# A change to a kernel

A Trainium2 kernel in Tile. Each change is traced through the code before it is run; then its result is given, and at the end why.

## The inputs

From the reference program:

~~~python
D_MODEL = 1024
BATCH = 1
SEQ = 256
DEPTH = 1
CHUNK = 64
CONV_DIM = D_MODEL
CONV_WIDTH = 31
GLA_HEADS = 4
GLA_DK = D_MODEL // 2
GLA_DV = D_MODEL
GLA_HK = GLA_DK // GLA_HEADS
GLA_HV = GLA_DV // GLA_HEADS
GATE_RANK = 16
GATE_TAU = 16.0
N_GROUPS = 8
EXPERTS_PER_GROUP = 8
N_EXPERTS = N_GROUPS * EXPERTS_PER_GROUP
TOP_K = 2
D_EXPERT = D_MODEL // 2
MOE_BLOCK = 128
LN_EPS = 1e-5
RMS_EPS = 1e-6
DEEPNORM_ALPHA = (2.0 * DEPTH) ** 0.25
DEEPNORM_BETA = (8.0 * DEPTH) ** -0.25
IN_SPLITS = (CONV_DIM, CONV_DIM, GLA_DK, GLA_DK, GLA_DV, GLA_DV, GATE_RANK, D_MODEL, D_MODEL)
D_IN_PROJ = sum(IN_SPLITS)
PLE_DIM = 256
EPS = 1e-6
LRU_WIDTH = 1024
LRU_BLOCKS = 8
LRU_BLOCK = LRU_WIDTH // LRU_BLOCKS
LRU_CONV = 4
LRU_C = 8.0
N_HEADS = 8
HEAD_DIM = 128
N_KV_HEADS = 2
GROUP = N_HEADS // N_KV_HEADS
ATTN_WIDTH = N_HEADS * HEAD_DIM
KV_WIDTH = N_KV_HEADS * HEAD_DIM
IDX_HEADS = 8
IDX_DIM = 64
TOPK_MAX = 256
Q_BLOCK = 128
N_BUCKETS = 32
MAX_DISTANCE = 128
D_FF = 3072
def setup_inputs(seed=0):
    out = dict(first_inputs(seed))
    for name, value in second_inputs(seed + 1).items():
        if name != "x":
            out[name + "_2"] = value
    return out
def setup_inputs(seed=0):
    import zlib
    import numpy as np
    out = dict(_drawn_inputs(seed))
    spreads = {}
    factors = {'b_in': 3.885,
     'conv_b': 3.681,
     'conv_ln_g': 2.86,
     'conv_ln_b': 5.34,
     'b_conv_out': 4.132,
     'b_gate_up': 3.554,
     'gla_norm_g': 3.708,
     'b_router_group': 6.873,
     'b_router_expert': 7.423,
     'lru_conv_b_2': 4.165,
     'lru_ba_2': 64.0,
     'lru_bx_2': 43.147,
     'q_norm_2': 8.0,
     'k_norm_2': 8.0,
     'ffn_conv_b_2': 8.0,
     'ple_norm_2': 7.568}
    for name, (base, spread) in spreads.items():
        noise = np.random.default_rng([zlib.crc32(name.encode()), seed]).standard_normal(out[name].shape)
        drawn = base * np.exp(spread * noise) if base else spread * noise
        out[name] = __import__('jax').numpy.asarray(drawn.astype(out[name].dtype))
    for name, factor in factors.items():
        out[name] = (out[name] * factor).astype(out[name].dtype)
    return out
~~~

## The kernel

This version passes the check below. Parts that the changes do not touch are left out, as marked.

~~~python
import math
from contextlib import ExitStack
import numpy as np
import concourse.bass as bass
import concourse.tile as tile
from concourse import mybir
F32 = mybir.dt.float32
F32R = mybir.dt.float32r
I32 = mybir.dt.int32
U32 = mybir.dt.uint32
AF = mybir.ActivationFunctionType
ALU = mybir.AluOpType
AX = mybir.AxisListType
PSUM = bass.MemoryType.PSUM
T = 256
D = 1024
P = 128
KC = D // P
NT = T // P
# ... lines 20 to 23 left out
N_EXP = 64
CAP = 32
# ... lines 26 to 39 left out
VEC = {}
ROW = {}
CON = {}
# ... lines 43 to 59 left out
NCON = _pack(CON, [("ident", 128), ("sl", 128), ("su", 128), ("cind", 2), ("iota", 64), ("causal", 128), ("buck", 384)])
# ... lines 61 to 65 left out
def consts():
# ... lines 67 to 71 left out
    put("ident", np.eye(P))
# ... lines 73 to 84 left out
def layout(inp):
# ... lines 86 to 109 left out
    wm = np.empty((N_EXP, 6, P, 2, 1024), np.float32)
    wm[:, 0:4, :, :, 0:512] = g["w1"][0].reshape(N_EXP, 4, 2, P, 512).transpose(0, 1, 3, 2, 4)
    wm[:, 0:4, :, :, 512:1024] = g["w3"][0].reshape(N_EXP, 4, 2, P, 512).transpose(0, 1, 3, 2, 4)
    wm[:, 4:6] = g["w2"][0].reshape(N_EXP, 4, P, 2, 512).transpose(0, 3, 2, 1, 4).reshape(N_EXP, 2, P, 2, 1024)
    out["wm"] = wm.reshape(N_EXP, 6, P, 2048)
# ... lines 115 to 142 left out
    row = {
        "b_k": b1("k"), "b_v": b1("v"), "b_out": g["b_out"][0],
        "ln1_g": g["ln1_g"][0], "ln1_b": g["ln1_b"][0],
        "ln2_g": g["ln2_g"][0], "ln2_b": g["ln2_b"][0],
        "mix_norm": g["mix_norm_2"][0], "ffn_norm": g["ffn_norm_2"][0], "ple_norm": g["ple_norm_2"][0],
        "b_rt": np.concatenate([g["b_router_group"][0], g["b_router_expert"][0]]),
# ... lines 149 to 152 left out
def nop():
    pass
class Builder:
    def __init__(self, tc, I, ctx, probe=None):
        self.tc, self.nc, self.I = tc, tc.nc, I
# ... lines 158 to 161 left out
        self.after, self.ready = None, []
        pool = lambda **k: ctx.enter_context(tc.tile_pool(**k))
        self.cpool = pool(name="cpool", bufs=1)
        self.ring = pool(name="ring", bufs=N_RING[0])
# ... lines 166 to 174 left out
    def nm(self, s):
        self.n += 1
        return f"{s}_{self.n}"
    def t(self, pool, shape, tag, dt=F32, bufs=None):
        kw = {} if bufs is None else {"bufs": bufs}
        return pool.tile(shape, dt, tag=tag, name=self.nm(tag), **kw)
    def ps(self):
        return self.t(self.psum, [P, 512], "ps")
    def v(self, name, i=0, n=1):
        o, _ = VEC[name]
        return self.vec[:, o + i:o + i + n]
    def c(self, name):
        o, n = CON[name]
        return self.con[:, o:o + n]
    def row(self, pool, name, tag=None, n=None, bufs=None):
        o, w = ROW[name]
        t = self.t(pool, [P, w], tag or name, bufs=bufs)
        self.nc.sync.dma_start(t, self.I["row"][0:1, o:o + w].to_broadcast([P, w]))
        return t
    def spread_row(self, t, name):
        nc = self.nc
        o, w = ROW[name]
        nc.scalar.dma_start(t[0:1, :], self.I["row"][0:1, o:o + w])
        def part(c):
            ps = self.ps()
            nc.tensor.matmul(ps, self.ones[0:1, :], t[0:1, c:c + 512], start=True, stop=True)
            nc.scalar.copy(t[:, c:c + 512], ps)
        return [lambda c=c: part(c) for c in range(0, w, 512)]
    def load_gain(self, name):
        o, w = ROW[name]
        self.nc.sync.dma_start(self.gain, self.I["row"][0:1, o:o + w].to_broadcast([P, w]))
    def load(self, src, pool=None):
        w = self.t(pool or self.ring, [P, 2048], "w")
        self.nc.sync.dma_start(w, src)
        return w
    def next_w(self):
# ... lines 211 to 213 left out
        return self.load(self.W[self.wi - 1])
    def pump(self, n=None):
        if n is None:
# ... lines 217 to 221 left out
        for _ in range(min(n, len(self.bg))):
            self.bg.pop(0)()
    def split(self, src, shape, pool, tag="hl"):
# ... lines 225 to 228 left out
        for i in range(n):
            ks = slice(i * shape[1] // n, (i + 1) * shape[1] // n)
            nc.scalar.copy(hi[:, ks], src[:, ks])
            with self.tc.issue_after(self.after.ins) if self.after is not None else ExitStack():
# ... lines 233 to 235 left out
    def split_psum(self, hi, lo, ps):
        self.nc.scalar.copy(hi, ps)
        return self.nc.vector.tensor_tensor(lo, ps, hi.bitcast(F32), ALU.subtract)
    def proj_T(self, n, xh, xl, evac, j0=0):
        nc = self.nc
        for j in range(j0, j0 + n):
# ... lines 242 to 244 left out
            for m in range(2):
                o = ps[:, m, :]
                ms = slice(m * P, (m + 1) * P)
# ... lines 248 to 255 left out
    def proj_tok(self, nk, xh, xl, evac):
        nc = self.nc
        pss = [self.ps() for _ in range(NT)]
        for kg in range(nk):
            w = self.next_w().rearrange("p (k c) -> p k c", k=4)
            hi, lo = self.split(w, [P, 4, 512], self.hl)
            for t in range(NT):
                ts = slice(t * P, (t + 1) * P)
# ... lines 264 to 281 left out
    def norm_gain(self, st, t, y, out, g):
# ... lines 283 to 287 left out
        for c in range(2):
            cs = slice(c * 512, (c + 1) * 512)
            r = nc.vector.scalar_tensor_tensor(out[:, cs], y[c], mv[:, 0:1], g[:, cs], ALU.subtract, ALU.mult)
        return rs, r
    def norm_end(self, out, rs, b):
        for c in range(2):
            cs = slice(c * 512, (c + 1) * 512)
            self.nc.vector.scalar_tensor_tensor(out[:, cs], out[:, cs], rs, b[:, cs], ALU.mult, ALU.add)
    def setup(self):
        nc, I = self.nc, self.I
# ... lines 298 to 300 left out
        self.xt = self.t(self.ring, [P, KC, T], "w")
        for h in range(2):
            hs = slice(4 * h, 4 * h + 4)
            nc.sync.dma_start(self.xt[:, hs, :], I["xT"].rearrange("p (k t) -> p k t", k=KC)[:, hs, :])
        w = self.t(self.ring, [P, 2048], "w")
        for h in range(2):
            nc.sync.dma_start(w[:, h * 1024:(h + 1) * 1024], I["w1"][0][:, h * 1024:(h + 1) * 1024])
# ... lines 308 to 310 left out
        nc.sync.dma_start(self.wsm, I["wsm"].rearrange("p (k c) -> p k c", k=KC))
        nc.sync.dma_start(self.vec, I["vec"])
        nc.sync.dma_start(self.con, I["con"])
        nc.sync.dma_start(self.rel, I["rel"])
        o, n = ROW["b_rt"]
        self.b_rt = self.t(cp, [P, n], "b_rt")
        nc.sync.dma_start(self.b_rt[0:1, :], I["row"][0:1, o:o + n])
    def block1(self):
        nc, I, tc = self.nc, self.I, self.tc
        self.W, self.wi = I["w1"], 0
        ident = self.c("ident")
        with ExitStack() as es:
# ... lines 323 to 326 left out
            s = self.s1 = self.moe_ctx.enter_context(tc.tile_pool(name="s1", bufs=5))
            self.g8 = self.moe_ctx.enter_context(tc.tile_pool(name="g8", bufs=4))
# ... lines 329 to 332 left out
            def q4(shape):
                if not rest:
                    w = self.t(self.g8, [P, 2, 1024], "w")
# ... lines 336 to 341 left out
            for h in range(2):
                hs = slice(4 * h, 4 * h + 4)
                nc.scalar.copy(xh[:, hs, :], xtv[:, hs, :])
                nc.vector.tensor_tensor(xl[:, hs, :], xtv[:, hs, :], xh[:, hs, :].bitcast(F32), ALU.subtract)
            gup = self.t(g4, [P, 513], "gup")
            nc.sync.dma_start(gup, I["gup"])
# ... lines 348 to 386 left out
            self.fg += [nop] * 5 + [dec0] + [nop] * 6 + [dec1, nop, dec2, nop, dec3, dec4]
            u = s8([P, 8, T])
            acc = self.t(self.pa, [P, 8, T], "w")
            cw = VEC["conv_w"][0]
            def tap(m, j):
                wj = self.vec[:, cw + m * CW + j:cw + m * CW + j + 1]
                d = CW - 1 - j
                a = acc[:, m, d:]
# ... lines 395 to 431 left out
            for c in range(2):
                cs = slice(c * 512, (c + 1) * 512)
# ... lines 434 to 436 left out
            def state(n):
                t, r = n // 2, (n % 2) * 64
                st = q4([P, 4, 256])
                for hp in range(2):
                    ps = self.ps()
                    for i in range(2):
                        h = 2 * hp + i
                        nc.tensor.matmul(ps[:, i * 256:(i + 1) * 256], kt[r:r + 64, t, h * P:(h + 1) * P],
                                         vt[r:r + 64, t, h * 256:(h + 1) * 256], start=True, stop=True, tile_position=(r, 0))
                    if n == 0:
                        nc.scalar.copy(st[:, 2 * hp:2 * hp + 2, :], ps.rearrange("p (i v) -> p i v", i=2))
                        continue
# ... lines 449 to 453 left out
            def outs(t):
                ssq = self.t(self.small, [P, 4], "ssq")
                for hp in range(2):
                    ps = self.ps()
                    pso[t, hp] = ps
                    for i in range(2):
                        h = 2 * hp + i
                        for b in range(2):
                            n = 2 * t + b
                            nc.tensor.matmul(ps[b * 64:(b + 1) * 64, i * 256:(i + 1) * 256], qt[:, h, n * 64:(n + 1) * 64],
                                             states[n][:, h, :], start=True, stop=True, tile_position=(0, b * 64))
# ... lines 465 to 469 left out
            def outT(t, hp):
# ... lines 471 to 475 left out
                for i in range(4):
                    nc.tensor.transpose(ps[:, i * P:(i + 1) * P], og[:, i * P:(i + 1) * P], ident)
                fs, ts = slice(4 * hp, 4 * hp + 4), slice(t * P, (t + 1) * P)
# ... lines 479 to 483 left out
            def gate(b0):
                sg = [q4([P, 4, T]) for _ in range(2)]
# ... lines 486 to 491 left out
            self.early = [self.load(I["wm"][0, 0], s), self.load(I["wm"][0, 1], self.pb)]
# ... lines 493 to 497 left out
            self.probe("conv", acc)
            zs = []
            self.conv_norm(acc, s8, q4, g4, zs)
# ... lines 501 to 506 left out
            self.early += [self.load(I["wm"][0, 2 + j], p) for j, p in enumerate((s, s, self.g8))]
            mh, ml = self.t(late, [P, 8, T], "m", F32R), self.t(late, [P, 8, T], "m", F32R)
            def ev_c(j, o):
                sv = sga[j // 2][:, 2 * (j % 2):2 * (j % 2) + 2, :]
                js = slice(2 * j, 2 * j + 2)
# ... lines 512 to 516 left out
                nc.scalar.copy(mh[:, js, :], sv)
                nc.vector.tensor_tensor(ml[:, js, :], sv, mh[:, js, :].bitcast(F32), ALU.subtract)
            self.proj_T(4, zh, zl, ev_c)
            self.early.append(self.load(I["wm"][0, 5], self.pa))
# ... lines 521 to 523 left out
            nc.sync.dma_start(x1, I["x"].rearrange("p (t d) -> p t d", t=NT))
            self.load_gain("b_out")
            ln = self.t(s, [P, 2 * D], "w")
            for i, n in enumerate(("ln1_g", "ln1_b")):
                o, w = ROW[n]
                nc.sync.dma_start(ln[:, i * D:(i + 1) * D], I["row"][0:1, o:o + w].to_broadcast([P, w]))
# ... lines 530 to 537 left out
            def rbias0():
# ... lines 539 to 542 left out
                nc.scalar.copy(self.b_rt[0:1, :], ps[0:1, :72])
            def rbias1():
                ps = self.ps()
                nc.tensor.matmul(ps[:, :72], self.ones[0:1, :], self.b_rt[0:1, :], start=True, stop=True)
                nc.scalar.copy(self.b_rt, ps[:, :72])
            self.fg += [rbias0, nop, rbias1]
# ... lines 549 to 552 left out
    def conv_norm(self, acc, s8, q4, g4, zs):
        nc = self.nc
        bc = lambda v: v.rearrange("p (o t) -> p o t", o=1).to_broadcast([P, 4, T])
        mean, diag = self.t(g4, [P, T], "mean"), self.t(g4, [P, NT, P], "diag")
        pv, rstd = [], []
        def n1():
            ps = self.ps()
            for m in range(8):
                nc.tensor.matmul(ps[:, :T], self.ones, acc[:, m, :], start=(m == 0), stop=(m == 7))
            nc.scalar.mul(mean, ps[:, :T], 1.0 / D)
            pv.extend([self.ps(), self.ps()])
        def n2(h):
            hs = slice(4 * h, 4 * h + 4)
            nc.vector.tensor_tensor(acc[:, hs, :], acc[:, hs, :], bc(mean), ALU.subtract)
            sq = q4([P, 4, T])
            nc.scalar.activation(sq, acc[:, hs, :], AF.Square)
# ... lines 569 to 572 left out
        def n3():
            for t in range(NT):
                rs = self.t(self.small, [P, 1], "crs")
                self.rpow(rs, pv[t][:, 0:1], 1.0 / D, LN_EPS)
                nc.vector.tensor_scalar(diag[:, t, :], self.c("ident"), rs, None, ALU.mult)
# ... lines 578 to 582 left out
        def n4(h):
            zh, zl = zs
            hs = slice(4 * h, 4 * h + 4)
            nc.vector.tensor_tensor(acc[:, hs, :], acc[:, hs, :], bc(rstd[0]), ALU.mult)
            for m in range(4 * h, 4 * h + 4):
                nc.scalar.activation(acc[:, m, :], acc[:, m, :], AF.Silu, bias=self.v("cln_b", m), scale=self.v("cln_g", m))
            nc.scalar.copy(zh[:, hs, :], acc[:, hs, :])
            nc.vector.tensor_tensor(zl[:, hs, :], acc[:, hs, :], zh[:, hs, :].bitcast(F32), ALU.subtract)
        self.fg += [n1, lambda: n2(0), lambda: n2(1), n3, n3b, lambda: n4(0), lambda: n4(1)]
    def route(self, q, al, pool):
        nc = self.nc
        ident = self.c("ident")
# ... lines 595 to 604 left out
        nc.scalar.mul(al[:, 0, :], ident, ALPHA)
# ... lines 606 to 608 left out
        for t in range(NT):
            r, last = self.norm_gain(st, t, [x1[:, t, c * 512:(c + 1) * 512] for c in range(2)], x1[:, t, :], g)
            rs.append(r)
            ts = slice(t * P, (t + 1) * P)
            for h in range(2):
                ps = self.ps()
                for i in range(4):
                    f = 4 * h + i
                    nc.tensor.transpose(ps[:, i * P:(i + 1) * P], x1[:, t, f * P:(f + 1) * P], ident)
                nc.scalar.copy(x1T[:, 4 * h:4 * h + 4, ts], ps.rearrange("p (i t) -> p i t", i=4))
# ... lines 619 to 622 left out
        with self.tc.issue_after(last.ins):
            for t in range(NT):
                nc.vector.scalar_tensor_tensor(lg[:, t, :], pl[t][:, :72], rs[t], self.b_rt, ALU.mult, ALU.add)
            for t in range(NT):
                self.norm_end(x1[:, t, :], rs[t], b)
        self.probe("x1", x1)
        self.acc = [[self.ps() for _ in range(2)] for _ in range(NT)]
        def acc0(t):
            for c in range(2):
                nc.tensor.matmul(self.acc[t][c], al[:, t, :], x1[:, t, c * 512:(c + 1) * 512], start=True, stop=True)
        acc0(0)
        B8 = [P, NT, 8]
        last = lambda a: a.rearrange("p (t o) -> p t o", o=1).to_broadcast(B8)
        io8 = self.c("iota")[:, 0:8].rearrange("p (o e) -> p o e", o=1).to_broadcast(B8)
        cand = sm(B8, "cand")
        im = sm([P, NT], "im")
        def first_max(src, tag):
            m, oh = sm([P, NT], tag + "m"), sm(B8, tag + "o")
            nc.vector.tensor_reduce(m, src, AX.X, ALU.max)
            nc.vector.tensor_tensor(cand, src, last(m), ALU.is_equal)
            nc.vector.scalar_tensor_tensor(cand, cand, -100.0, io8, ALU.mult, ALU.add)
            nc.vector.tensor_reduce(im, cand, AX.X, ALU.min)
            nc.vector.tensor_tensor(oh, cand, last(im), ALU.is_equal)
            return m, oh
        gl = lg[:, :, 0:8]
        gm, oh = first_max(gl, "g")
        tmp = sm([P, NT, 8, 8], "tmp")
        for t in range(NT):
            nc.vector.tensor_tensor(tmp[:, t], lg[:, t, 8:72].rearrange("p (g e) -> p e g", g=8),
                                    oh[:, t, :].rearrange("p (o g) -> p o g", o=1).to_broadcast([P, 8, 8]), ALU.mult)
        el = sm(B8, "el")
        r = nc.vector.tensor_reduce(el, tmp, AX.X, ALU.add)
        with self.tc.issue_after(r.ins):
            nc.vector.tensor_scalar(al[:, 1, :], ident, ALPHA, None, ALU.mult)
        acc0(1)
        v1, e1 = first_max(el, "a")
        nc.vector.scalar_tensor_tensor(el, e1, -3.0e38, el, ALU.mult, ALU.add)
        v2, e2 = first_max(el, "b")
        ee = sm(B8, "ee")
        nc.vector.tensor_tensor(ee, e1, e2, ALU.add)
        ind = sm([P, NT, 64], "ind")
        def spread(out, e, t):
            nc.vector.tensor_tensor(out.rearrange("p (g e) -> p g e", g=8),
                                    oh[:, t, :].rearrange("p (g o) -> p g o", o=1).to_broadcast([P, 8, 8]),
                                    e[:, t, :].rearrange("p (o e) -> p o e", o=1).to_broadcast([P, 8, 8]), ALU.mult)
        for t in range(NT):
            spread(ind[:, t, :], ee, t)
        rk = self.rk
        ps = self.ps()
        nc.tensor.matmul(ps[:, 0:64], self.c("su"), ind[:, 0, :], start=True, stop=True)
        nc.tensor.matmul(ps[:, 64:128], self.c("su"), ind[:, 1, :], start=True, stop=False)
        nc.tensor.matmul(ps[:, 64:128], self.ones, ind[:, 0, :], start=False, stop=True)
        nc.vector.scalar_tensor_tensor(rk, ps[:, 0:128].rearrange("p (t e) -> p t e", t=NT), 1.0, ind, ALU.add, ALU.mult)
        nc.vector.tensor_scalar(rk, rk, -1.0, None, ALU.add)
        d, se, w1 = sm([P, NT], "d"), sm([P, NT], "se"), sm([P, NT], "w1")
        ex = sm(B8, "ex")
        nc.vector.tensor_tensor(ex, gl, last(gm), ALU.subtract)
        nc.scalar.activation(ex, ex, AF.Exp)
        nc.vector.tensor_reduce(se, ex, AX.X, ALU.add)
        nc.vector.tensor_tensor(d, v2, v1, ALU.subtract)
        nc.scalar.activation(d, d, AF.Exp)
        nc.vector.scalar_tensor_tensor(w1, d, 1.0, se, ALU.add, ALU.mult)
        nc.vector.reciprocal(w1, w1)
        nc.vector.tensor_tensor(e2, e2, last(d), ALU.mult)
        nc.vector.tensor_tensor(e1, e1, e2, ALU.add)
        nc.vector.tensor_tensor(e1, e1, last(w1), ALU.mult)
        for t in range(NT):
            spread(self.wt[:, t, :], e1, t)
        ps = self.ps()
        nc.tensor.matmul(ps[:, :64], self.ones, ind[:, 0, :], start=True, stop=False)
        nc.tensor.matmul(ps[:, :64], self.ones, ind[:, 1, :], start=False, stop=True)
        cnt = sm([P, 64], "cnt")
        nc.vector.tensor_copy(cnt, ps[:, :64])
        self.probe("rk", rk)
        self.probe("wt", self.wt)
        return cnt
    def gather(self, G, xg, ne):
        nc = self.nc
        n = ne * CAP
        for k in range(KC):
            ps = self.ps()
            for t in range(NT):
# ... lines 705 to 711 stand in the diff
            w = wts[k // 2][:, (k % 2) * 1024:(k % 2 + 1) * 1024]
            for j in range(4):
                nc.tensor.matmul(pa[j * 32:(j + 1) * 32, :256], xg[:, k, c0:c0 + CAP], w[:, j * 256:(j + 1) * 256],
                                 start=(k == 0), stop=(k == KC - 1), tile_position=(0, j * 32), skip_group_check=True)
        h = self.t(q, [64, 256], "h")
        nc.scalar.activation(h, pa[0:64, :256], AF.Silu)
        nc.vector.tensor_tensor(h, h, pa[64:128, :256], ALU.mult)
        pt = self.ps()
        for i in range(2):
            nc.tensor.transpose(pt[:, i * 64:(i + 1) * 64], h[:, i * P:(i + 1) * P], self.c("ident")[0:64, 0:64])
        hT = self.t(q, [P, 2, 2, CAP], "hT")
        nc.vector.tensor_copy(hT, pt[:, 0:128].rearrange("p (i a c) -> p i a c", i=2, a=2))
        for c in range(2):
            py = self.ps()
            for k in range(4):
                w = wts[4 + c][:, k * 512:(k + 1) * 512]
# ... lines 728 to 736 stand in the diff
                eng(ys[r0:r0 + CAP, c * 512 + j * P:c * 512 + (j + 1) * P], py[j * 32:(j + 1) * 32, :P])
    def combine(self, WT, ys, rows=P):
        for t in range(NT):
            for c in range(2):
                self.nc.tensor.matmul(self.acc[t][c], WT[:rows, t * P:(t + 1) * P], ys[:rows, c * 512:(c + 1) * 512],
                                      start=False, stop=True, skip_group_check=True)
    def moe(self):
        nc, tc = self.nc, self.tc
        wm = self.I["wm"]
        with ExitStack() as es:
            es.enter_context(self.moe_ctx)
            pool = lambda **k: es.enter_context(tc.tile_pool(side="right", **k))
            q = pool(name="mq", bufs=2)
            s = pool(name="ms", bufs=1)
            self.rk = self.t(s, [P, NT, 64], "rk", bufs=1)
            self.wt = self.t(s, [P, NT, 64], "wt", bufs=1)
            r3 = es.enter_context(ExitStack())
            ring3 = r3.enter_context(tc.tile_pool(name="ring3", bufs=N_RING[2], side="right"))
            cnt = self.route(self.t(s, [P, D], "ys"), self.t(s, [P, NT, 4 * CAP], "W"), ring3)
            rk, wt = self.rk, self.wt
            iota = self.c("iota")
            turn = [self.s1, self.pb, self.s1, self.s1, self.g8, self.pa] + [self.ring2] * N_RING[1] + [self.g8] * 3 \
                + [self.s1] * 2 + [self.ring] * N_RING[0] + [ring3] * N_RING[2]
            self.nl = 6
            def load(src):
                if self.early:
                    return self.early.pop(0)
                pool = turn[self.nl % len(turn)]
                self.nl += 1
                return load(src) if pool is self.pb and self.rb is not None else self.load(src, pool)
            self.rb = None
            for g in range(16):
                gs = slice(g * 4, (g + 1) * 4)
                G = self.t(s, [P, NT, 4 * CAP], "G")
                W = self.t(s, [P, NT, 4 * CAP], "W")
                for t in range(NT):
                    Gv = G[:, t].rearrange("p (e c) -> p e c", c=CAP)
                    nc.vector.tensor_tensor(
                        Gv, iota[:, 0:CAP].rearrange("p (o c) -> p o c", o=1).to_broadcast([P, 4, CAP]),
                        rk[:, t, gs].rearrange("p (e o) -> p e o", o=1).to_broadcast([P, 4, CAP]), ALU.is_equal)
                    nc.vector.tensor_tensor(
                        W[:, t].rearrange("p (e c) -> p e c", c=CAP), Gv,
                        wt[:, t, gs].rearrange("p (e o) -> p e o", o=1).to_broadcast([P, 4, CAP]), ALU.mult)
                xg = self.t(s, [P, KC, 4 * CAP], "xg")
                self.gather(G, xg, 4)
                ps = self.ps()
                for t in range(NT):
# ... lines 784 to 795 stand in the diff
                        rows = self.spread_row(lg, "ln2_g") + self.spread_row(lb, "ln2_b")
# ... lines 797 to 802 stand in the diff
                    if e == E_BIAS:
                        self.rb = self.t(self.pb, [P, 8, T], "w")
# ... lines 805 to 811 stand in the diff
                    self.ln_stats(st, t, c, self.acc[t][c])
            ss = self.t(self.small, [P, NT, 2], "rss")
            for t in range(NT):
                self.norm_end(self.x1[:, t, :], self.norm_gain(st, t, self.acc[t], self.x1[:, t, :], lg)[0], lb)
                for c in range(2):
                    self.sq_half(ss, t, c)
            self.probe("x2", self.x1)
            r3.close()
            return ss
    def moe_rest_tables(self, cnt, s):
        nc = self.nc
        f = lambda tag: self.t(s, [P, 64], tag, bufs=1)
        st, en = f("nbs"), f("nbe")
        w = self.t(s, [P, NT, 4 * CAP], "W")
        nb, tmp = w[:, 0, 0:64], w[:, 1, 0:64]
        nc.vector.tensor_scalar(nb, cnt, float(CAP), None, ALU.is_gt)
        for m in range(2, T // CAP):
            nc.vector.tensor_scalar(tmp, cnt, float(CAP * m), None, ALU.is_gt)
            nc.vector.tensor_tensor(nb, nb, tmp, ALU.add)
        nc.vector.tensor_tensor_scan(en, self.ones[:, 0:64], nb, 0.0, ALU.mult, ALU.add)
        nc.vector.tensor_tensor(st, en, nb, ALU.subtract)
        tot = self.t(s, [P, 1], "ntot", I32, bufs=1)
        nc.vector.tensor_copy(tot, en[:, 63:64])
        jc = self.t(s, [P, 1], "jc", bufs=1)
        nc.vector.memset(jc, 0.0)
        return st, en, tot, jc
    def moe_rest(self, tabs, rk, wt, s, q):
        nc, tc = self.nc, self.tc
        st, en, tot, jc = tabs
        iota = self.c("iota")
        total = nc.values_load(tot[0:1, 0:1], min_val=0, max_val=N_BLK)
        with tc.If(total > 0):
            with tc.For_i(0, total, 1):
                S = self.t(s, [P, 64], "rS", bufs=1)
                a = self.t(s, [P, 64], "ra", bufs=1)
                nc.vector.tensor_scalar(S, st, jc, None, ALU.is_le)
                nc.vector.tensor_scalar(a, en, jc, None, ALU.is_gt)
                nc.vector.tensor_tensor(S, S, a, ALU.mult)
                ef = self.t(s, [P, 2], "ref", bufs=1)
                ei = self.t(s, [P, 1], "rei", I32, bufs=1)
                nc.vector.tensor_tensor(a, S, iota, ALU.mult)
                nc.vector.tensor_reduce(ef[:, 0:1], a, AX.X, ALU.add)
                nc.vector.tensor_copy(ei, ef[:, 0:1])
                nc.vector.tensor_scalar(a, st, jc, -1.0, ALU.subtract, ALU.mult)
                nc.vector.scalar_tensor_tensor(a, a, 1.0, S, ALU.add, ALU.mult)
                nc.vector.tensor_reduce(ef[:, 1:2], a, AX.X, ALU.add)
                nc.vector.tensor_scalar(ef[:, 1:2], ef[:, 1:2], float(CAP), None, ALU.mult)
                G = self.t(s, [P, NT, CAP], "rG", bufs=1)
                Wr = self.t(s, [P, NT, CAP], "rW", bufs=1)
                rw = self.t(s, [P, NT, 2], "rrw", bufs=1)
                for t in range(NT):
                    for i, src in enumerate((rk, wt)):
                        nc.vector.tensor_tensor(a, S, src[:, t, :], ALU.mult)
                        nc.vector.tensor_reduce(rw[:, t, i:i + 1], a, AX.X, ALU.add)
                    nc.vector.tensor_tensor(rw[:, t, 0:1], rw[:, t, 0:1], ef[:, 1:2], ALU.subtract)
                    nc.vector.tensor_scalar(G[:, t, :], iota[:, 0:CAP], rw[:, t, 0:1], None, ALU.is_equal)
# ... lines 868 to 874 stand in the diff
                xg = tail[:, D + T:D + 2 * T].rearrange("p (k c) -> p k c", k=KC)
                self.gather(G, xg, 1)
                ps = self.ps()
                for t in range(NT):
                    nc.tensor.transpose(ps[0:CAP, t * P:(t + 1) * P], Wr[:, t, :], self.c("ident"))
                nc.vector.tensor_copy(WT[0:CAP, :], ps[0:CAP, :T])
                self.expert(wts, xg, 0, ys, 0, q)
                self.combine(WT, ys, CAP)
    def early_bias(self, j0, n, rel):
        nc = self.nc
        o, _ = CON["buck"]
        ps = self.ps()
        for i in range(n):
            j = j0 + i
            x = 127 - j if j < 128 else 127 + 128 - (j - 128)
            nc.tensor.matmul(ps[:, i * 8:(i + 1) * 8], self.con[0:32, o + x:o + x + P], rel, start=True, stop=True)
        nc.vector.tensor_copy(self.rb[:, :, j0:j0 + n], ps[:, :n * 8].rearrange("p (j h) -> p h j", h=8))
    def sq_half(self, ss, t, c):
        j = self.ps()
        self.nc.scalar.activation(j, self.x1[:, t, c * 512:(c + 1) * 512], AF.Square, scale=D ** -0.5, accum_out=ss[:, t, c:c + 1])
    def rms_T(self, ss, s8, q):
        nc = self.nc
        hi, lo = s8([P, KC, T], F32R), s8([P, KC, T], F32R)
        rs = self.t(self.small, [P, NT], "rrs")
        for t in range(NT):
            m = self.t(self.small, [P, 1], "rms")
            nc.vector.tensor_scalar(m, ss[:, t, 0:1], ss[:, t, 1:2], RMS_EPS, ALU.add, ALU.add)
            nc.gpsimd.tensor_tensor(rs[:, t:t + 1], m, self.mhalf[:, :1], ALU.pow)
        for t in range(NT):
            xs = self.t(q, [P, D], "q", bufs=self.nq)
            for b in range(2):
                bs = slice(b * 512, (b + 1) * 512)
                nc.vector.scalar_tensor_tensor(xs[:, bs], self.x1[:, t, bs], rs[:, t:t + 1], self.gain[:, bs], ALU.mult, ALU.mult)
                ps = self.ps()
                for i in range(4):
                    f = 4 * b + i
                    nc.tensor.transpose(ps[:, i * P:(i + 1) * P], xs[:, f * P:(f + 1) * P], self.c("ident"))
                r = self.split_psum(hi[:, 4 * b:4 * b + 4, t * P:(t + 1) * P], lo[:, 4 * b:4 * b + 4, t * P:(t + 1) * P],
                                ps.rearrange("p (i t) -> p i t", i=4))
        return hi, lo, r
    def softplus_neg(self, out, lam):
        nc = self.nc
        f = lambda tag: self.t(self.small, [P, 8], tag)
        a, e, y, y2, z = f("sp1"), f("sp2"), f("sp3"), f("sp4"), f("sp5")
        nc.scalar.activation(a, lam, AF.Abs)
        nc.scalar.activation(e, a, AF.Exp, scale=-1.0)
        nc.vector.tensor_scalar(y, e, 2.0, None, ALU.add)
        nc.vector.reciprocal(y, y)
        nc.vector.tensor_tensor(y, y, e, ALU.mult)
        nc.vector.tensor_tensor(y2, y, y, ALU.mult)
        nc.vector.memset(z, 1.0 / 19.0)
        for k in (17, 15, 13, 11, 9, 7, 5, 3, 1):
            nc.vector.tensor_tensor(z, z, y2, ALU.mult)
            nc.vector.tensor_scalar(z, z, 1.0 / k, None, ALU.add)
        nc.vector.scalar_tensor_tensor(z, z, 2.0, y, ALU.mult, ALU.mult)
        nc.vector.tensor_scalar(a, lam, -1.0, 0.0, ALU.mult, ALU.max)
        nc.vector.tensor_tensor(out, z, a, ALU.add)
    def ple(self, c):
        nc = self.nc
        w = self.t(self.ring, [P, 2048], "w")
        nc.sync.dma_start(w[:, 0:1536], self.I["wpp"][c])
        pss = []
        for t in range(NT):
            pss.append(self.ps())
            for k in range(2):
                nc.tensor.matmul(pss[t], w[:, D + k * T + t * P:D + k * T + (t + 1) * P], w[:, k * 512:(k + 1) * 512],
                                 start=(k == 0), stop=(k == 1))
        return pss
    def block2(self, out, ss):
        nc, I, tc = self.nc, self.I, self.tc
        self.W, self.wi = I["w2"], 0
        x = self.x1
        ident = self.c("ident")
        def q4(shape, dt=F32):
            return self.t(qp, shape, "q", dt)
        with ExitStack() as es:
            self.hl = es.enter_context(tc.tile_pool(name="hl2", bufs=3))
            s = es.enter_context(tc.tile_pool(name="s2", bufs=6))
            inner = es.enter_context(ExitStack())
            qp = inner.enter_context(tc.tile_pool(name="q2", bufs=7))
# ... lines 955 to 962 left out
            wab = self.load(I["wab"]).rearrange("p (n d) -> p n d", n=16)
            xh, xl, self.after = self.rms_T(ss, s8, qp)
            self.load_gain("ffn_norm")
            at = inner.enter_context(tc.tile_pool(name="at", bufs=1))
            bg = self.bg.append
            self.npump = 1
            yh, yl = s8([P, 8, T], F32R), s8([P, 8, T], F32R)
# ... lines 970 to 1019 left out
            self.proj_tok(2, xh, xl, lambda t, o: nc.scalar.copy(kv[:, t, :], o))
# ... lines 1021 to 1034 left out
            def ktrans():
                psk = self.ps()
                for t in range(NT):
                    for h in range(2):
                        nc.tensor.transpose(psk[:, h * T + t * P:h * T + (t + 1) * P], kv[:, t, h * P:(h + 1) * P], ident)
# ... lines 1040 to 1042 left out
            pss = [self.ps() for _ in range(NT)]
            def ev_q(j, o):
# ... lines 1045 to 1051 left out
                self.fg += [nop, sums]
# ... lines 1053 to 1060 left out
            self.proj_T(2, xh, xl, lambda j, o: nc.scalar.copy(qiT[:, 2 * j:2 * j + 2, :], o))
            wsm2 = self.t(self.ring, [P, KC, 72], "w")
            nc.sync.dma_start(wsm2, I["wsm2"].rearrange("p (k c) -> p k c", k=KC))
# ... lines 1064 to 1071 left out
            nc.scalar.copy(wiT[64:72, :], ps[64:72, :T])
            for r in (0, 64):
                nc.scalar.copy(kiT[r:r + 64, :], ps[0:64, :T])
            wis = self.t(at, [P, NT, 8], "wis")
            def wiswap():
                ps = self.ps()
                for t in range(NT):
                    nc.tensor.transpose(ps[:, t * 8:(t + 1) * 8], wiT[64:72, t * P:(t + 1) * P], ident[64:72, 64:72])
# ... lines 1080 to 1084 left out
            def score(t, h):
                n, sc = (t + 1) * P, neg[t]
                ps = self.ps()
                r0 = (h % 2) * 64
                nc.tensor.matmul(ps[:, :n], qiT[r0:r0 + 64, h // 2, t * P:(t + 1) * P], kiT[r0:r0 + 64, :n], start=True, stop=True,
                                 tile_position=(r0, 0))
# ... lines 1091 to 1111 left out
            for f in (ktrans, nop, nop, wiswap):
# ... lines 1113 to 1134 left out
            def probT(t, h):
                L = Ls.pop((t, h))
                pt = self.ps()
                for b in range(t + 1):
                    nc.tensor.transpose(pt[:, b * P:(b + 1) * P], L[:, b * P:(b + 1) * P], ident)
                if t == 0:
                    nc.scalar.copy(PT0[:, h, :], pt[:, :P])
                else:
                    nc.scalar.copy(PT1[:, :, h, :], pt[:, :2 * P].rearrange("p (b t) -> p b t", b=2))
# ... lines 1144 to 1158 left out
            def ev_l(j, o):
                i = slice(2 * (j % 2), 2 * (j % 2) + 2)
                js = slice(2 * j, 2 * j + 2)
# ... lines 1162 to 1164 left out
                nc.scalar.copy(yh[:, js, :], gl)
                nc.vector.tensor_tensor(yl[:, js, :], gl, yh[:, js, :].bitcast(F32), ALU.subtract)
# ... lines 1167 to 1169 left out
            for g in range(2):
# ... lines 1171 to 1173 left out
                self.proj_T(2, yh, yl, lambda j, o: nc.vector.scalar_tensor_tensor(
                    m1[:, 2 * j:2 * j + 2, :], sg[:, 2 * (j % 2):2 * (j % 2) + 2, :], 1.0, o, ALU.add, ALU.mult), 2 * g)
            self.probe("m1a", m1)
            sgb = [q4([P, 4, T]) for _ in range(2)]
# ... lines 1178 to 1181 left out
            for h in range(2):
                hs = slice(4 * h, 4 * h + 4)
# ... lines 1184 to 1193 left out
            def ev_b(j, o):
                m = slice(2 * j, 2 * j + 2)
# ... lines 1196 to 1198 left out
                nc.scalar.copy(mh[:, m, :], m1[:, m, :])
# ... lines 1200 to 1215 left out
            def ple_norm(c):
                pss = self.ple(c)
                r = self.rms_T(ss, s8, qp)
                for t in range(NT):
                    nc.scalar.copy(pp[:, t, c * 512:(c + 1) * 512], pss[t])
# ... lines 1221 to 1225 left out
            for i in range(12):
# ... lines 1227 to 1243 left out
                def ev_fu(j, o):
                    js = slice(2 * (j % 4), 2 * (j % 4) + 2)
                    nc.vector.tensor_tensor(gt, gt, o, ALU.mult)
                    h, l = hh[j // 4][:, js, :], hl[j // 4][:, js, :]
                    nc.scalar.copy(h, gt)
# ... lines 1249 to 1261 left out
            for c in range(2):
                cs = slice(c * 512, (c + 1) * 512)
# ... lines 1264 to 1270 left out
def kernel(**inputs):
# ... lines 1272 to 1275 left out
    arrays, I = {}, {}
    for name, a in lay.items():
        arrays[f"in_{name}_dram"] = a
        I[name] = nc.dram_tensor(f"in_{name}_dram", a.shape, mybir.dt.from_np(a.dtype), kind="ExternalInput").ap()
    out = nc.dram_tensor("out_0_dram", (1, T, D), F32, kind="ExternalOutput").ap()
    with tile.TileContext(nc) as tc, ExitStack() as ctx:
        b = Builder(tc, I, ctx)
# ... lines 1283 to 1288 left out
~~~

## The check

Each version is built for the chip and then run in the instruction-level simulator with its race detector on. The run must end, and the outputs must be finite and agree with the reference within bounds. A version can fail by a data race, a semaphore race, a deadlock, NaN or inf, wrong values, a read of memory that it has not written, or a refusal by the build. The simulator fills memory that was never written with NaN and refuses most reads of bytes that still belong to an earlier tile. Tile gives a tile its slot at its first write; tiles of one tag take their slots in the order in which the code first writes them, while other ready work may be reordered; a deadlock over slots is found when the kernel is built.

## Change 1, to the kernel above

~~~diff
--- before.py
+++ after.py
@@ -705,7 +705,7 @@
                 nc.tensor.matmul(ps[:, :n], self.x1[:, t, k * P:(k + 1) * P], G[:, t, :n], start=(t == 0), stop=(t == NT - 1))
             eng = nc.scalar.copy if k % 2 else nc.vector.tensor_copy
             eng(xg[:, k, :n], ps[:, :n])
-    def expert(self, wts, xg, c0, ys, r0, q, last=False):
+    def expert(self, wts, xg, c0, ys, r0, q, last=None):
         nc = self.nc
         pa = self.ps()
         for k in range(KC):
@@ -728,9 +728,11 @@
                 for j in range(4):
                     nc.tensor.matmul(py[j * 32:(j + 1) * 32, :P], hT[:, k % 2, k // 2, :], w[:, j * P:(j + 1) * P],
                                      start=(k == 0), stop=(k == 3), tile_position=(0, j * 32), skip_group_check=True)
-            if last:
+            if last is not None:
                 eng = nc.scalar.copy if c else nc.vector.tensor_copy
                 eng(ys[:, c * P:(c + 1) * P], py[:, :P])
+                if c == 0:
+                    last()
                 continue
             for j in range(4):
                 eng = nc.scalar.copy if j % 2 else nc.vector.tensor_copy
@@ -784,12 +786,20 @@
                     nc.tensor.transpose(ps[:, t * P:(t + 1) * P], W[:, t, :], self.c("ident"))
                 WT = self.t(s, [P, T], "WT")
                 nc.scalar.copy(WT, ps[:, :T])
+                if g == 15:
+                    for t in range(NT):
+                        nc.vector.tensor_tensor(
+                            W[:, t].rearrange("p (j c) -> p j c", j=4), G[:, t, 3 * CAP:].rearrange("p (o c) -> p o c", o=1).to_broadcast([P, 4, CAP]),
+                            wt[:, t, N_EXP - 1:].rearrange("p (e o) -> p e o", o=1).to_broadcast([P, 4, CAP]), ALU.mult)
+                    ps = self.ps()
+                    for t in range(NT):
+                        nc.tensor.transpose(ps[:, t * P:(t + 1) * P], W[:, t, :], self.c("ident"))
+                    WL = self.t(s, [P, T], "W")
+                    nc.scalar.copy(WL, ps[:, :T])
                 ys = self.t(s, [P, D], "ys")
                 for i in range(4):
                     e = 4 * g + i
                     wts = [load(wm[e, j]) for j in range(6)]
-                    if e == N_EXP - 1:
-                        self.moe_rest(tabs, rk, wt, s, q)
                     if e == 60:
                         lgb = self.t(ring3, [P, 2048], "w")
                         lg, lb = lgb[:, 0:D], lgb[:, D:]
@@ -797,6 +807,17 @@
                     if e == 62:
                         for f in rows:
                             f()
+                    if e == N_EXP - 1:
+                        self.combine(WT, ys, 3 * CAP)
+                        yl = self.t(s, [P, T], "G")
+                        self.expert(wts, xg, i * CAP, yl, 0, q, lambda: self.moe_rest(tabs, rk, wt, s, q))
+                        for c in range(2):
+                            for t in range(NT):
+                                for j in range(4):
+                                    js = slice(j * CAP, (j + 1) * CAP)
+                                    nc.tensor.matmul(self.acc[t][c][:, j * P:(j + 1) * P], WL[js, t * P:(t + 1) * P], yl[js, c * P:(c + 1) * P],
+                                                     start=False, stop=True, tile_position=(j * CAP, 0), skip_group_check=True)
+                        break
                     self.expert(wts, xg, i * CAP, ys, i * CAP, q)
                     if e == 1:
                         tabs = self.moe_rest_tables(cnt, s)
@@ -805,7 +826,8 @@
                     j = N_BIAS * (e - E_BIAS)
                     if 0 <= j < T:
                         self.early_bias(j, min(N_BIAS, T - j), self.rel)
-                self.combine(WT, ys)
+                if g < 15:
+                    self.combine(WT, ys)
             st = self.t(self.small, [P, NT, 2, 6], "bst", bufs=1)
             for t in range(NT):
                 for c in range(2):
@@ -868,7 +890,7 @@
                     nc.vector.tensor_scalar(Wr[:, t, :], G[:, t, :], rw[:, t, 1:2], None, ALU.mult)
                 nc.vector.tensor_scalar(jc, jc, 1.0, None, ALU.add)
                 e = nc.sync.value_load(ei[0:1, 0:1], min_val=0, max_val=N_EXP - 1)
-                wts = [self.load(self.I["wm"][bass.ds(e, 1), j].rearrange("o p c -> (o p) c"), self.s1 if j < 2 else self.g8)
+                wts = [self.load(self.I["wm"][bass.ds(e, 1), j].rearrange("o p c -> (o p) c"), self.s1 if j < 2 else self.ring)
                        for j in range(6)]
                 tail = self.t(self.pa, [P, 2048], "w")
                 ys, WT = tail[:, 0:D], tail[:, D:D + T]
~~~

### Trace

1. The hunks, in order.
- Hunk 1: `expert` takes `last=None` in place of `last=False`.
- Hunk 2: the `last` branch copies `py[:, :P]` whole into `ys[:, c * P:(c + 1) * P]` and calls `last()` after `c == 0`. It touches tag "ps" and the weight tiles `wts`.
- Hunk 3: for `g == 15`, `W` is rewritten from `G[:, t, 3 * CAP:]` and `wt[:, t, 63:]`, transposed into a new "ps" tile, and copied into the new tile `WL`, pool `s`, tag "W". The `moe_rest` call before expert 63 is removed.
- Hunk 4: for `e == 63`, `combine` runs on 96 rows, `yl` is a new tile of tag "G", `expert` runs with `moe_rest` as callback, and 16 row-tiled matmuls write `self.acc[t][c]`.
- Hunk 5: the closing `combine` is skipped for `g == 15`.
- Hunk 6: `moe_rest` loads `wts[2..5]` from `self.ring` in place of `self.g8`.

2. Values of the new path. `py[j * 32:(j + 1) * 32, :P]` holds, for output half `c`, columns `c * 512 + j * 128` onward of the 32 capacity slots. So `yl[j * 32 + s, c * 128 + x]` is output column `c * 512 + j * 128 + x` of slot `s`. All 128 partitions of `py[:, :P]` are written by the four `j` groups, and both halves of `yl` are written before the 16 matmuls read them.
`W[p, t, j, s]` becomes `G[p, t, 96 + s] * wt[p, t, 63]` for every `j`. After the transpose, `WL[j * 32 + s, t * 128 + p]` is the weight of token `p` in slot `s`. The matmul `WL[js, t-block].T @ yl[js, c-block]` gives [128 tokens, 128 columns] for `acc[t][c][:, j * P:(j + 1) * P]`. The indices agree. `wt[:, t, 63:]` is [P, 1], viewed [P, 1, 1], and is broadcast to [P, 4, 32] with zero steps along free dims only.

3. Is `ys` read where it is unwritten? For `g == 15`, experts 60, 61 and 62 write rows 0 to 95. `self.combine(WT, ys, 3 * CAP)` reads `ys[:96]` and `WT[:96]`. Rows 96 to 127 are never read, since `if g < 15` skips the full combine. The `break` skips the lines after `self.expert` for `e == 63`. Of those, `e == 1` does not apply; `E_BIAS` and `N_BIAS` are left out.

4. Slot of `WL`. Pool "ms" has `bufs=1`, so tag "W" has one slot. `WL` is first written by `nc.scalar.copy(WL, ps[:, :T])`, and it needs `W` released. The last readers of `W` are the two new transposes into `ps`, which the copy already depends on. They do not wait on `WL`, so there is no cycle. `WL` is 1 KiB per partition, the same as `W` at [P, 2, 128] fp32. The rewrite of `W` follows the first transposes as a tracked write-after-read on one tile.

5. Slot of `yl`. Tag "G" also has one slot. The last readers of `G` are `gather` and the new `tensor_tensor`, both before expert 60. `yl` is first written after `py` of expert 63, so the slot is free by then. `moe_rest` uses "rG" and "rW", so it does not compete for "G" or "W".

6. What is live across the `tc.If` in `moe_rest`, now placed between `c == 0` and `c == 1` of expert 63? The block is scheduled as a unit, so a tile read after it holds its slot through it. Those tiles are `hT` (pool "mq", `bufs=2`), `wts[5]`, `yl`, `WL` and the four `acc` banks. The inner `expert` takes the second slot of "hT", and with one inner allocation two slots are enough. `pa`, `pt` and the first `py` have their last readers before the block, so no extra "ps" slot is held.

7. Weight slots inside the block. `moe_rest` needs 2 slots of `s1`, 4 of `self.ring` and `tail` from `self.pa`. `self.nl` starts at 6 after six early loads, so `wts[5]` of expert 63 is load 383 and comes from `turn[383 % len(turn)]`. `N_RING` is left out, so that pool cannot be named. If it is `self.pa`, or a `ring` with four slots, the block waits on a slot freed only after it. The printed lines do not decide this.

8. The 16 new matmuls on TensorE, with their neighbours. `self.acc[t][c]` is one `[P, 512]` fp32 tile, 2 KiB per partition, which is one bank. For `c = 0, t = 0`:
- `j = 0`: operands at partitions 0 to 31, `tile_position=(0, 0)`, output columns 0 to 127.
- `j = 1`: partitions 32 to 63, `(32, 0)`, columns 128 to 255.
- `j = 2`: `(64, 0)`, columns 256 to 383.
- `j = 3`: `(96, 0)`, columns 384 to 511.
Each output spans all 128 partitions, hence all four quadrants of the same bank. The tile rows match the operand start partitions, so the positions are legal. The pattern repeats for the last pair `c = 1, t = 1`.

9. Does anything order those four writes? The Trainium skill, "TensorE: Matmul & The Clock Gate", states that matmuls in distinct row groups run concurrently, starting about 4 ns apart. In-order start and end therefore does not prevent overlap. The Trainium skill, "PSUM — Partial Sum Buffer", states that different row tiles must not access one bank at the same time, that software has to synchronise them, and that such writes of one tiling mode into one bank and quadrant raise the collision error at four or more fp32 columns per matmul. Here each has 128 columns. Tile gives two TensorE instructions queue order only, which does not cover writes from different row tiles into one bank. The four column ranges are disjoint, so no data dependency links them, and all four share one PSUM tile. `skip_group_check=True` concerns the accumulation group and adds no wait. The inputs `WL` and `yl` are complete for all `j` at once, so the four issue back to back. This is a bank conflict.

10. Contrast with the existing tiled matmuls. `expert` uses `(0, j * 32)`, column tiles on disjoint partitions, which may share a bank. `state` uses one row offset `r` for both writes into a given `ps`, and `score` takes a fresh `self.ps()` per matmul. None puts different row tiles into one PSUM tile.

11. Written bits. `acc0` writes each whole bank with `start=True`, which sets the bits on all 512 columns. All later writes use `start=False`, so the new matmuls add as intended.

12. Weighing. Values, first writes and the "W", "G" and "hT" slots close in steps 2 to 6 and 11. A slot deadlock at build rests on the unseen `N_RING` and is only possible. The four row-tile writes into one bank of `self.acc[t][c]` occur on every run, with no wait between them. The forecast is a PSUM bank conflict reported as a data race at the new matmuls.

Verdict before the run: it fails with a data race (chance of passing: 17 in 100).

### Result

The version failed with a data race.

~~~text
PsumBankConflict: PSUM bank conflict (core 0): PE WRITE(ps_279_2805) and the earlier PE WRITE(ps_279_2805) both use PSUM bank 2, partitions 0-31, and nothing orders them: the earlier instruction is PE instruction #6647 and engine PE is only synchronized with PE instructions through #6646. PSUM collision: two Tensor Engine matmuls from different row tiles (stationary operands at SBUF partitions 0 and 32, tiling mode 32x128) write the same PSUM bank quadrant (partitions 0-127 and 0-127) without ordering. The PE array runs different row tiles of one tiling mode concurrently; on trn2 this is NRT error 1004 (PSUM_COLLISION) at 4 or more fp32 columns per matmul and silently wrong sums at 1-2 columns.
Prior Instruction I-10284 :  PE Matmult wait:S[DVE_49]>=1008 out=[dt.float32@ps_279_2805_set:[[512, 128], [1, 128]]] in=[dt.float32@G_1315_10002_set:[[256, 32], [1, 128]], dt.float32@W_1266_9683_set:[[256, 32], [1, 128]]] start_tensor_calc=False stop_tensor_calc=True tile_size=(32, 128) tile_position=(0, 0) 
Current Instruction I-10285 :  PE Matmult out=[dt.float32@ps_279_2805_set+128:[[512, 128], [1, 128]]] in=[dt.float32@G_1315_10002_set+8192:[[256, 32], [1, 128]], dt.float32@W_1266_9683_set+8192:[[256, 32], [1, 128]]] start_tensor_calc=False stop_tensor_calc=True tile_size=(32, 128) tile_position=(32, 0) 
~~~

## Trying a fix

Step 9 found this: I-10284 and I-10285 are its j = 0 and j = 1 matmuls, at tile_position (0, 0) and (32, 0), both writing ps_279_2805 in bank 2. Masked 128-row stationaries give every write one row tile and keep `yl` compact.

~~~diff
--- before.py
+++ after.py
@@ -810,4 +810,9 @@
                     if e == N_EXP - 1:
                         self.combine(WT, ys, 3 * CAP)
+                        WD = self.t(s, [P, D], "ys")
+                        nc.vector.memset(WD, 0.0)
+                        for j in range(4):
+                            js = slice(j * CAP, (j + 1) * CAP)
+                            nc.vector.tensor_copy(WD[js, j * T:(j + 1) * T], WL[js, :])
                         yl = self.t(s, [P, T], "G")
                         self.expert(wts, xg, i * CAP, yl, 0, q, lambda: self.moe_rest(tabs, rk, wt, s, q))
@@ -815,7 +820,6 @@
                             for t in range(NT):
                                 for j in range(4):
-                                    js = slice(j * CAP, (j + 1) * CAP)
-                                    nc.tensor.matmul(self.acc[t][c][:, j * P:(j + 1) * P], WL[js, t * P:(t + 1) * P], yl[js, c * P:(c + 1) * P],
-                                                     start=False, stop=True, tile_position=(j * CAP, 0), skip_group_check=True)
+                                    nc.tensor.matmul(self.acc[t][c][:, j * P:(j + 1) * P], WD[:, j * T + t * P:j * T + (t + 1) * P],
+                                                     yl[:, c * P:(c + 1) * P], start=False, stop=True, skip_group_check=True)
                         break
                     self.expert(wts, xg, i * CAP, ys, i * CAP, q)
~~~

All 16 matmuls now contract 128 rows in one row tile, so queue order suffices. Outside block `j`, `WD` is zero and `yl` is finite, so the sums stay the same. `WD` takes the 4 KiB "ys" slot after the 96-row `combine` and adds no space. `moe_rest` needs no "ys" slot, so no cycle forms. The failing version already passed the build; a fault hidden behind the first remains the main risk. Chance of passing: 88 in 100.

The patched version passed the check.

The run bears out that masked full-height stationaries leave no bank conflict and give values within bounds; it was not run on a chip, and the memset and the copies were not tested alone. The patch cures the fault. It keeps the compact `yl`, the callback and the 16 matmuls, but gives up the overlap of row tiles and adds a memset and four copies. Zeros around the blocks of `yl`, with `WL` as the full-height stationary, should also do, but that was not run.

## Why change 1 failed

The Trainium skill, "PSUM — Partial Sum Buffer", gives the rule: different row tiles must not access one bank at once, and software must synchronise them. Before the change `combine` protected these lines: it wrote each bank with one matmul whose operands start at partition 0, so queue order was enough.

A chip would be harmed: the message reports error 1004 from four fp32 columns per matmul, and these write 128 (not run on a chip).

The trace in hindsight. Step 9 decided it, on the geometry of step 8.

Step 7 says `wts[5]` "comes from `turn[383 % len(turn)]`". This holds only without skips: `load` advances `self.nl` again whenever the turn falls on `self.pb` after `self.rb` is set, so the index is 383 plus the skips. Step 6 says "Those tiles are" and omits `lgb` and `self.x1`, which are also read after the block.

Steps 3 and 7 rested on the left-out `E_BIAS`, `N_BIAS` and `N_RING`. The failing version built and ran up to the new matmuls, which settles the slot deadlock doubt of step 7. The patched version keeps the `break` and passed, which supports step 3. It ran to the end with the same column layout of `yl` and the same weights, which supports the values of step 2 and the written bits of step 11.

To carry over. When a change adds matmuls with different row values in `tile_position`, check whether their outputs share a PSUM tile. Writes from different row tiles to disjoint columns of one bank on the same quadrants can still collide, and queue order on TensorE does not separate them. A wait of the later matmul for the earlier one does, and matmuls of one row tile need none.
